# A change to a kernel

A Trainium2 kernel in Tile. Each change is traced through the code before it is run; then its result is given, and at the end why.

## The inputs

From the reference program:

~~~python
D_MODEL = 1024
BATCH = 1
SEQ = 2048
DEPTH = 1
GRID_W = 64
CTX_LEN = 256
N_MIXERS = 2
N_A_LAYERS = (DEPTH + N_MIXERS - 1) // N_MIXERS
N_B_LAYERS = DEPTH // N_MIXERS
EPS = 1e-6
HG_EXPAND = 128
HG_HEADS = D_MODEL // HG_EXPAND
HG_DK = HG_EXPAND
HG_DV = D_MODEL // HG_HEADS
HG_F = HG_HEADS * HG_DK
CHUNK = 64
D_RNN = D_MODEL
LRU_BLOCKS = 4
LRU_BW = D_RNN // LRU_BLOCKS
LRU_CONV_W = 4
LRU_C = 8.0
D_FF = 2816
FFN_CONV_W = 3
kernel_name = "hybrid_hgrn2_rglru_convffn_prefix_dit"
_drawn_inputs = setup_inputs
def setup_inputs(seed: int = 0) -> dict:
    key = jax.random.key(seed)
    ks = iter(jax.random.split(key, 32))
    nrm = lambda shape, s: jax.random.normal(next(ks), shape, jnp.float32) * s
    D = D_MODEL
    a0 = jax.random.uniform(next(ks), (N_B_LAYERS, 2, D_RNN), jnp.float32, 0.9, 0.999)
    sig = a0 ** (1.0 / LRU_C)
    lam = jnp.log(sig) - jnp.log1p(-sig)
    return {
        "x": nrm((BATCH, SEQ, D), 1.0),
        "c": nrm((BATCH, D), 1.0),
        "ctx": nrm((BATCH, CTX_LEN, D), 1.0),
        "c_ctx": nrm((D,), 1.0),
        "w_ada": nrm((DEPTH, D, 6 * D), D ** -0.5),
        "b_ada": nrm((DEPTH, 6 * D), 0.02),
        "norm_g": 1.0 + nrm((DEPTH, 2, D), 0.02),
        "hg_w_in": nrm((N_A_LAYERS, D, 5 * D), D ** -0.5),
        "hg_lb_logits": nrm((N_A_LAYERS + 1, 2, HG_F), 0.1),
        "hg_gnorm": 1.0 + nrm((N_A_LAYERS, HG_DV), 0.02),
        "hg_w_out": nrm((N_A_LAYERS, D, D), D ** -0.5),
        "lru_w_in": nrm((N_B_LAYERS, D, 2 * D_RNN), D ** -0.5),
        "lru_conv_w": nrm((N_B_LAYERS, LRU_CONV_W, D_RNN), LRU_CONV_W ** -0.5),
        "lru_conv_b": nrm((N_B_LAYERS, D_RNN), 0.02),
        "lru_wa": nrm((N_B_LAYERS, 2, LRU_BLOCKS, LRU_BW, LRU_BW), LRU_BW ** -0.5),
        "lru_ba": nrm((N_B_LAYERS, 2, D_RNN), 0.02),
        "lru_wx": nrm((N_B_LAYERS, 2, LRU_BLOCKS, LRU_BW, LRU_BW), LRU_BW ** -0.5),
        "lru_bx": nrm((N_B_LAYERS, 2, D_RNN), 0.02),
        "lru_lambda": lam,
        "lru_w_out": nrm((N_B_LAYERS, D_RNN, D), D_RNN ** -0.5),
        "ffn_w_up": nrm((DEPTH, D, 2 * D_FF), D ** -0.5),
        "ffn_conv_w": nrm((DEPTH, FFN_CONV_W, 2 * D_FF), FFN_CONV_W ** -0.5),
        "ffn_conv_b": nrm((DEPTH, 2 * D_FF), 0.02),
        "ffn_w_down": nrm((DEPTH, D_FF, D), D_FF ** -0.5),
        "final_g": 1.0 + nrm((D,), 0.02),
    }
def setup_inputs(seed=0):
    import zlib
    import numpy as np
    out = dict(_drawn_inputs(seed))
    spreads = {}
    factors = {'ctx': 8.0,
     'c_ctx': 6.804,
     'norm_g': 3.368,
     'hg_lb_logits': 8.0,
     'hg_gnorm': 4.748,
     'ffn_conv_b': 5.261,
     'final_g': 2.82}
    for name, (base, spread) in spreads.items():
        noise = np.random.default_rng([zlib.crc32(name.encode()), seed]).standard_normal(out[name].shape)
        drawn = base * np.exp(spread * noise) if base else spread * noise
        out[name] = __import__('jax').numpy.asarray(drawn.astype(out[name].dtype))
    for name, factor in factors.items():
        out[name] = (out[name] * factor).astype(out[name].dtype)
    return out
~~~

## The kernel

This version passes the check below. Parts that the changes do not touch are left out, as marked.

~~~python
import heapq
import numpy as np
from contextlib import ExitStack, contextmanager
import concourse.bass as bass
import concourse.tile as tile
import concourse.bacc as bacc
from concourse import mybir
from concourse.bass_utils import run_bass_kernel_spmd
F32 = mybir.dt.float32
F32R = mybir.dt.float32r
BF16 = mybir.dt.bfloat16
U32 = mybir.dt.uint32
AF = mybir.ActivationFunctionType
OP = mybir.AluOpType
# ... lines 15 to 17 left out
D = 1024
T = 2048
TC = 256
NH = 8
KT = 8
# ... lines 23 to 29 left out
V_C, V_CC, V_NG, V_LB, V_GN, V_BA, V_N = 0, 8, 16, 32, 64, 65, 113
V_CW, V_CB = 0, 132
V_CN = 176
UT = 4
NS = 4 * UT
SEG = 33
def body(ctx, tc, a, out):
    nc = tc.nc
    pe, act, dve, pool, sp = nc.tensor, nc.scalar, nc.vector, nc.gpsimd, nc.sync
    cst = ctx.enter_context(tc.tile_pool(name="cst", bufs=1))
    dr = ctx.enter_context(tc.tile_pool(name="dr", bufs=1, space=DRAM))
    m_rows = [dr.tile([1, D], F32, name=f"m_row{i}") for i in range(4)]
    stash = [dr.tile([128, 4, NH, 128], F32, name=f"stash{i}") for i in range(NT)]
    wsc_d = [dr.tile([128, D], F32, name=f"wsc{k}") for k in range(KT)]
    lat_d = [dr.tile([128, D], F32, name=f"lat{i}") for i in range(NT)]
    vec = cst.tile([128, V_N], F32, name="vec")
    sp.dma_start(vec, a["vecs"])
# ... lines 47 to 54 left out
    def rms_scale(dst, ss, n, width):
        dve.tensor_scalar(dst, ss, 1.0 / width, EPS, OP.mult, OP.add)
        pool.tensor_tensor(dst, dst, mhalf[:, 0:n], OP.pow)
    def split(h, l, src):
        i = act.activation(h, src, AF.Copy)
        j = dve.tensor_tensor(l, src, h.bitcast(F32), OP.subtract)
        return i.ins, j.ins
    @contextmanager
    def behind_of(pair):
        with tc.issue_after(pair[0]), tc.issue_after(pair[1]):
            yield
# ... lines 66 to 75 left out
    def normalize(xt, junk, stp, on_act=False):
        ss = stp.tile([128, 1], F32, name="ss", tag="ss", bufs=2)
        rs = stp.tile([128, 1], F32, name="rs", tag="rs", bufs=2)
        act.activation(junk, xt, AF.Square, accum_out=ss)
        rms_scale(rs, ss, 1, D)
        if on_act:
            act.activation(xt, xt, AF.Copy, scale=rs)
        else:
            dve.tensor_scalar(xt, xt, rs, None, OP.mult)
    def transpose_mod(xt, hm, g, psp, A, B, tag, bufs, on_act):
        tp = psp.tile([128, 4, 128], F32, name="tp", tag=tag, bufs=bufs)
        for j in range(4):
            k = g * 4 + j
            pe.transpose(tp[:, j, :], xt[:, k * 128:(k + 1) * 128], ident)
        for j in range(4):
            k = g * 4 + j
            if on_act:
                act.activation(hm[:, k, :], tp[:, j, :], AF.Identity, bias=B[:, k:k + 1],
                               scale=A[:, k:k + 1])
            else:
                dve.tensor_scalar(hm[:, k, :], tp[:, j, :], A[:, k:k + 1], B[:, k:k + 1],
                                  OP.mult, OP.add)
# ... lines 98 to 107 left out
    gp = pool_(c1, "gp", 2)
# ... lines 109 to 119 left out
    def put_tok(hm, t, kh):
        b = lp.tile([128, 2, 4, 128], F32R, name="stg", tag="stg", bufs=1)
        split(b[:, 0], b[:, 1], hm[:, 4 * kh:4 * kh + 4])
# ... lines 123 to 126 left out
    def load_w(h, ty):
        raw = rawp.tile([128, D], F32, name="raw", tag="raw")
        sp.dma_start(raw, a["w_in"][h, ty])
        w = wp.tile([128, 2, KT, 128], F32R, name="w", tag="w")
        split(w[:, 0], w[:, 1], raw.rearrange("p (k n) -> p k n", k=KT))
        return w
    def new_hm():
        return xp.tile([128, KT, 128], F32, name="hm", tag="hm", bufs=1)
    def load_x(xt, t, hm):
        x_tile(xt, t)
        normalize(xt, hm.rearrange("p k n -> p (k n)"), gp, on_act=True)
    HEAD0 = (2, 1, 3, 0)
    staged = {}
    def stage(t):
        tag = ("ke", "ke", "qp", "qp", "qi", "qi", "xt", "hm", "stg", "raw")[t + 2]
        p = {"xt": xp, "hm": xp, "stg": lp, "raw": rawp}.get(tag, gp)
        staged[t] = p.tile([128, D], F32, name="x0", tag=tag, bufs=1 if p in (xp, lp) else 2)
        x_tile(staged[t], t)
    def turn_tok(tp, ts, ks):
        for i, k in enumerate(ks):
            for j, t in enumerate(ts):
                pe.transpose(tp[:, i, j], staged[t][:, k * 128:(k + 1) * 128], ident)
    def modulated(hm, tp, k, m, on_act):
        if on_act:
            return act.activation(hm, tp, AF.Identity, bias=B1[m][:, k:k + 1], scale=A1[m][:, k:k + 1])
        return dve.tensor_scalar(hm, tp, A1[m][:, k:k + 1], B1[m][:, k:k + 1], OP.mult, OP.add)
    with ExitStack() as c0:
        p0s = pool_(c0, "p0s", space=PSUM)
        silv = sil.rearrange("p (two k) -> p k two", two=2)
        silp = gp.tile([128, KT, 32], F32, name="silp", tag="kt", bufs=2)
        tps = [p0s.tile([128, 2, 2, 128], F32, name="tp", tag=f"tp{g}", bufs=1) for g in range(2)]
        mp = p0s.tile([128, 512], F32, name="mps")
        mt = p0s.tile([128, 4, 128], F32, name="mt")
        tps += [p0s.tile([128, 2, 2, 128], F32, name="tp", tag=f"tp{g}", bufs=1) for g in (2, 3)]
        ada = [place(i, [128, 4, D], F32, "wada") for i in range(4)]
        junk = lp.tile([128, D], F32, name="junk", tag="stg", bufs=1)
        def ada_load(q, k, i):
            n = 2 * k + i
            q.dma_start(ada[n // 4][:, n % 4], a["w_ada"][k * 128:(k + 1) * 128, i * D:(i + 1) * D])
        def raw_w(ty):
            raw = rawp.tile([128, D], F32, name="raw", tag="raw")
            sp.dma_start(raw, a["w_in"][0, ty])
            return raw
        head0 = {}
        def split_head0(ty, raw):
# ... lines 172 to 190 stand in the diff
        late_junk = place(2, [128, D], F32, "junk")
        for k in range(KT):
            for c in range(4):
                n = 2 * k + c // 2
# ... lines 195 to 207 stand in the diff
        for i in (1, 0):
            dve.tensor_tensor(by_k(A1[i]), mv[:, 2:4, :, i], by_k(vec[:, V_BA + 8:V_BA + 16]), OP.add)
            dve.tensor_tensor(by_k(B1[i]), mv[:, 0:2, :, i], by_k(vec[:, V_BA:V_BA + 8]), OP.add)
            dve.scalar_tensor_tensor(A1[i], A1[i], 1.0, vec[:, V_NG:V_NG + 8], OP.add, OP.mult)
        hmc = [gp.tile([128, 2, 2, 128], F32, name="hm", tag="gv"[g % 2], bufs=2) for g in range(4)]
        def evict_ctx(g):
            return [modulated(hmc[g][:, i], tps[g][:, i], 2 * g + i, 1, i == 0).ins for i in range(2)]
        def split_ctx(g):
            b = cxt[:, g // 2, :, :, 2 * (g % 2):2 * (g % 2) + 2]
            return split(b[:, :, 0], b[:, :, 1], hmc[g].rearrange("p k s n -> p s k n"))
        made = evict_ctx(0)
        order = [(evict_ctx, 1), (split_ctx, 0), (evict_ctx, 2), (split_ctx, 1), (split_head0, 1),
                 (evict_ctx, 3), (split_ctx, 2), (split_ctx, 3)]
        for f, g in order:
# ... lines 222 to 238 stand in the diff
        e2 = lbw[:, 1, 0:32].rearrange("p (a b) -> p a b", a=2)
        pool.memset(eb, float(np.e))
        dve.tensor_tensor(mx, l0, l1, OP.max)
        dve.tensor_tensor(e2[:, 0], l0, mx, OP.subtract)
        dve.tensor_tensor(e2[:, 1], l1, mx, OP.subtract)
        e2f = e2.rearrange("p a b -> p (a b)")
        pool.tensor_tensor(e2f, eb, e2f, OP.pow)
        dve.tensor_tensor(mx, e2[:, 0], e2[:, 1], OP.add)
        dve.reciprocal(mx, mx)
        dve.tensor_tensor(lb, e2[:, 0], mx, OP.mult)
        dve.tensor_tensor(oml, e2[:, 1], mx, OP.mult)
    def gate_row(g, i, bias_col, p=rawp):
        sp.dma_start(g, m_rows[i].to_broadcast([128, D]))
        b = p.tile([128, D], F32, name="raw", tag="raw")
        sp.dma_start(b, a["b_ada"][:, bias_col:bias_col + D].to_broadcast([128, D]))
        dve.tensor_tensor(g, g, b, OP.add)
    wos = {}
    def w_out_part(v, k):
        i = 2 * (k // 4) + (v == "l")
        if i not in wos:
            wos[i] = place(i, [128, 4, D], F32R, "wo")
        return wos[i][:, k % 4]
    q4s = [slice(q4 * 4, (q4 + 1) * 4) for q4 in range(2)]
    def heads_core(kq, o_, t, oi_tile, small_tile, between=(), urgent=False):
        between = list(between)
        ss, rs = small_tile("ss8"), small_tile("rs8")
        ois = []
        for hs in q4s:
            oi = oi_tile()
            for j in range(4):
                h = hs.start + j
                pe.matmul(oi[:, j], kq[:, 1, h], Sb[:, h], start=True, stop=True)
            ois.append(oi)
        for hs, oi in zip(q4s, ois):
            o = o_[:, hs]
            dve.tensor_tensor(o, o, oi, OP.add)
            if between:
                between.pop(0)()
            act.activation(oi, o, AF.Square)
        def forward(hs):
            for h in hs:
                dve.scalar_tensor_tensor(Sb[:, h], Sb[:, h], decb[:, h, t:t + 1],
                                         kq[:, 0, h], OP.mult, OP.add)
        forward(range(0, 4) if urgent else range(NH))
        for hs, oi in zip(q4s, ois):
            dve.tensor_reduce(ss[:, hs], oi, AX.X, OP.add)
        if between:
            between.pop(0)()
        rms_scale(rs, ss, NH, 128)
# ... lines 288 to 290 left out
        dve.tensor_tensor(o, o, rs[:, 0:4, None].to_broadcast([128, 4, 128]), OP.mult)
        for h in range(4, NH):
            act.activation(o_[:, h], o_[:, h], AF.Copy, scale=rs[:, h:h + 1])
    def heads_turn(o_, g_, gh, gl, tp_tile):
        for hs in q4s:
            tp = tp_tile()
            for j in range(4):
                pe.transpose(tp[:, j], o_[:, hs.start + j], ident)
            dve.tensor_tensor(tp, tp, g_[:, hs], OP.mult)
            split(gh[:, hs], gl[:, hs], tp)
    first_out = []
    def mixer_scan():
# ... lines 303 to 335 left out
        clock = [0]
        agenda = []
        def at(when, f):
            heapq.heappush(agenda, (when, len(asked), f))
            asked.append(when)
# ... lines 341 to 344 left out
        def tick():
            clock[0] += 1
            run(clock[0])
        def step(z, w, r, k):
# ... lines 349 to 351 left out
            pe.matmul(z, w[:, 1, k], h, start=False, stop=k == KT - 1, skip_group_check=True)
            tick()
        def acc(z, w, rs):
            for k in range(KT):
                step(z, w, rs[k // 4], k)
# ... lines 357 to 361 left out
        def make_tok(t):
            got = []
            def load():
                got.append(xp.tile([128, D], F32, name="xt", tag="xt", bufs=1))
                got.append(new_hm())
                load_x(got[0], t, got[1])
# ... lines 368 to 370 left out
            return load, lambda: put(0), lambda: put(1)
        places = ("kv", "o", "tr")
        def unit_tok(u, k):
            tp = ps.tile([128, 1, UT, 128], F32, name="tp", tag=places[k % 3], bufs=1)
            turn_tok(tp, range(UT * u, UT * u + UT), (k,))
            hm = gp.tile([128, UT, 128], F32, name="hm", tag="g", bufs=2)
            modulated(hm, tp[:, 0], k, 0, k % 2 == 0)
            b = block(u, k // 4)[:, :, :, k % 4]
            return split(b[:, :, 0], b[:, :, 1], hm)
        def gates(d, h, u, z):
# ... lines 381 to 385 left out
            act.activation(F, F, AF.Identity, bias=lb[:, j:j + 1], scale=oml[:, j:j + 1])
        def swish(z, tag):
            x = gp.tile([128, UT, 128], F32, name=tag, tag=tag, bufs=2)
            act.activation(x, z, AF.Sigmoid)
            dve.tensor_tensor(x, z, x, OP.mult)
            return x
        def factors(h, u, t0, q):
# ... lines 393 to 395 left out
            S = gp.tile([128, 2, NS, SEG], F32, name="S", tag="S", bufs=1)[:, :, 0:ns]
            flat = lambda x: x.rearrange("p c t -> p (c t)")
            for d in range(2):
                dve.tensor_tensor_scan(flat(S[:, d]), flat(F[:, d]), flat(d1[:, 0:ns]), 0.0,
                                       OP.mult, OP.max)
            def mid(name, shape=(2, NS, 32), bufs=2):
                return gp.tile([128, *shape], F32, name=name, tag=name, bufs=bufs)
# ... lines 403 to 411 left out
            pool.tensor_tensor(pre[:, :, :, 2], pre[:, :, :, 1], tot[:, :, :, 1], OP.mult)
            pool.tensor_tensor(pre[:, :, :, 3], pre[:, :, :, 2], tot[:, :, :, 2], OP.mult)
            pool.tensor_tensor(sd, pre[:, :, :, 3], tot[:, :, :, 3], OP.mult)
            pool.tensor_copy(suf[:, :, :, 2], tot[:, :, :, 3])
            pool.tensor_tensor(suf[:, :, :, 1], suf[:, :, :, 2], tot[:, :, :, 2], OP.mult)
            pool.tensor_tensor(suf[:, :, :, 0], suf[:, :, :, 1], tot[:, :, :, 1], OP.mult)
            TBf = TB.rearrange("p r s g -> p r (s g)")
            def scaled(dst, src, w):
                w = w[..., None].to_broadcast(list(w.shape) + [32])
                dve.tensor_tensor(dst, src, w, OP.mult)
# ... lines 422 to 430 left out
            for d in range(2):
                Fr = flat(F[:, d])[:, ::-1]
                dve.tensor_tensor_scan(Fr, Fr, flat(d1)[:, ::-1], 1.0, OP.mult, OP.max)
# ... lines 434 to 437 left out
            dve.tensor_tensor(qp[:, 0], qv, F[:, 0, :, 1:SEG], OP.mult)
            dve.tensor_tensor(qp[:, 1], qv, F[:, 1, :, 32:0:-1], OP.mult)
# ... lines 440 to 454 left out
            dve.tensor_tensor(halves(qp, 1), halves(qp, 1), halves(rt, 1), OP.mult)
            kd = mid("kd", bufs=1)
            scaled(kd, ke, TBf[:, 0:4:3])
            dve.tensor_tensor(halves(ke, 0), halves(ke, 0), halves(rt, 0), OP.mult)
            return kd, sd, ke, qp, qi, qm, km
        def turned(kd, s0, n):
# ... lines 461 to 464 left out
            kt = gp.tile([128, 2, 2, 128], F32, name="kt", tag="kt", bufs=2)
            act.activation(kt[:, 0:n], tr, AF.Copy)
            return kt
        def values(z, n):
            vt = gp.tile([128, UT, 128], F32, name="vt", tag="vt", bufs=1)
            act.activation(vt[:, 0:n], z, AF.Copy)
            v = gp.tile([128, UT, 128], F32, name="v", tag="v", bufs=2)
            def turn():
# ... lines 473 to 475 left out
                act.activation(v[:, 0:n], tr, AF.Copy)
            return v, turn
        def context_state(h, kd, sd, v):
# ... lines 479 to 483 left out
            kb = gp.tile([128, 2, 128], F32, name="kb", tag="sk", bufs=2)
            act.activation(kb, kv[:, 0], AF.Copy)
            dve.tensor_copy(Sf[:, h], kv[:, 1, 0])
            dve.scalar_tensor_tensor(Sf[:, h], Sf[:, h], sd[:, 1, 1:2], kv[:, 1, 1],
                                     OP.mult, OP.add)
            dve.scalar_tensor_tensor(Sb[:, h], kb[:, 1], sd[:, 0, 0:1], kb[:, 0],
                                     OP.mult, OP.add)
# ... lines 491 to 494 left out
        def unit_steps(h, t0, made):
            kd, sd, ke, qp, qi, qm, km = made
            kts, states, vs = [], [], []
            at_ = gp.tile([128, UT, 128], F32, name="at", tag="at", bufs=2)
# ... lines 499 to 518 left out
            def stepped(p):
                if p == 0:
                    states.append(gp.tile([128, UT - 1, 128], F32, name="states", tag="states",
# ... lines 522 to 529 left out
                for i in range(1 if late else 2):
                    s = 2 * p + i
                    dve.scalar_tensor_tensor(st[s + 1], st[s], sd[:, 1, s:s + 1], kv[:, 1, i],
                                             OP.mult, OP.add)
                sk = gp.tile([128, 2, 128], F32, name="sk", tag="sk", bufs=2)
                act.activation(sk, kv[:, 0], AF.Copy)
# ... lines 536 to 542 left out
            def outputs(p):
# ... lines 544 to 556 left out
                so = gp.tile([128, 2, 128], F32, name="so", tag="so", bufs=2)
                act.activation(so[:, 0:n], o[:, 0:n], AF.Copy)
                for i in range(n):
                    q_.dma_start(stash[t0 + 2 * p + i][:, 2, h], so[:, i])
            def second():
                outputs(0)
                stepped(1)
            return scores, (vs.append, lambda: stepped(0), second, lambda: outputs(1))
        def keep_gate(h, t0, g):
            for i in range(UT):
                if is_late(h, t0 + i):
                    last_turn(g[:, i])
                else:
                    (act if h == NH - 1 and t0 >= HT else sp).dma_start(
                        stash[t0 + i][:, 3, h], g[:, i])
        spare = []
        def spare_raw():
            if not spare:
                spare.extend([hq.tile([128, 4, D], F32, name="spare", tag="cxt", bufs=1), 0])
            spare[1] += 1
            return spare[0][:, (spare[1] - 1) % 4]
# ... lines 578 to 596 stand in the diff
                    act.activation(row[:, n * 512:(n + 1) * 512], z, AF.Copy)
                sp.dma_start(m_rows[i], row)
                yield
        g1s = []
        def gate1():
# ... lines 602 to 612 stand in the diff
                p, tag = ((xp, "hm"), (xp, "xt"), (rawp, "raw"), (rawp, "raw"))[k]
                wraw[k] = p.tile([128, D], F32, name="wraw", tag=tag, bufs=1 if p is xp else 2)
            elif k % 2 == 0:
                w = wp.tile([128, 2, D], F32, name="wraw", tag="w")
                wraw[k], wraw[k + 1] = w[:, 0], w[:, 1]
            sp.dma_start(wraw[k], wsc_d[k])
        def split_out_weight(k):
            split(w_out_part("h", k), w_out_part("l", k), wraw[k])
        def load_top(hs):
            if not tops:
                tops.append(hq.tile([128, 4 * NH, 128], F32, name="top", tag="cxt", bufs=1))
                pool.tensor_copy(tops[0][:, 4 * (NH - 1):4 * (NH - 1) + 2], Sf[:, NH - 2:NH])
                gls.extend(p.tile([128, KT, 128], F32R, name="gh", tag=m, bufs=1)
                           for p, m in ((hp, "Sf"), (lp, "stg")))
            hs = slice(hs[0], hs[-1] + 1)
            for i in range(4):
# ... lines 629 to 638 stand in the diff
            r = slice(hs[0], hs[-1] + 1)
# ... lines 640 to 658 stand in the diff
            y = gp.tile([128, 2, 128], F32, name="y15", tag="so", bufs=2)
            act.activation(y[:, 0], o, AF.Square, accum_out=ss[:, 0:1])
            rms_scale(rs[:, 0:1], ss[:, 0:1], 1, 128)
            act.activation(y[:, 1], o, AF.Copy, scale=rs[:, 0:1])
            dve.scalar_tensor_tensor(Sb[:, h], Sb[:, h], decb[:, h, t:t + 1], last_kv[0][:, 1],
                                     OP.mult, OP.add)
            def turn():
                tp = ps.tile([128, 128], F32, name="tp", tag="tr")
                pe.transpose(tp, y[:, 1], ident)
                last_o.append(tp)
            at(clock[0] + 5, turn)
        def last_turn(g):
            h, tp = NH - 1, last_o[0]
            dve.tensor_tensor(tp, tp, g, OP.mult)
            split(gls[0][:, h], gls[1][:, h], tp)
            first_out.append(tuple(gls))
        rest = ada_rest()
        def head(g, h):
            w = head0 if g == h == 0 else {}
            def weight(ty):
                if ty not in w:
                    w[ty] = load_w(h, ty)
                return w[ty]
            t0 = [HT * g, HT * g + UT]
            first = g == h == 0
            made, vs, qs = {}, {}, {}
            if g == 0:
# ... lines 686 to 688 left out
                if first:
                    made_tok = []
                    for k in range(3):
                        at(clock[0] + 2 * k, lambda k=k: made_tok.append(unit_tok(0, k)))
                cv, turn = values(project(weight(3), None), 2)
                at(clock[0] + 2, turn)
                at(clock[0] + 6, lambda: context_state(h, ckd, csd, cv))
# ... lines 696 to 698 left out
            def query(u, after):
                q = swish(project(weight(0), u), "q")
                scores, made[u] = unit_steps(h, t0[u], factors(h, u, t0[u], q))
                at(clock[0] + after, scores)
            def value(u, after):
                v, turn = values(project(weight(3), u), UT)
                made[u][0](v)
                at(clock[0] + 2, turn)
                if after:
                    finish(u, after)
            def finish(u, after):
                for f, dt in zip(made[u][1:], after):
                    at(clock[0] + dt, f)
            def out_gate(u):
                keep_gate(h, t0[u], swish(project(weight(4), u), "g"))
            if first:
                zs = [ps.tile([128, UT, 128], F32, name="z", tag="pj", bufs=3) for _ in range(2)]
                def more(t):
                    with behind_of(made_tok[-1]):
                        normalize(staged[t], late_junk, gp)
                for i in range(UT):
                    at(clock[0] + 1 + 2 * i, lambda i=i: more(UT + i))
                for k in range(KT):
                    at(clock[0] + 10 + 2 * k, lambda k=k: unit_tok(1, k))
                for k in range(KT):
                    for d, z in enumerate(zs):
                        step(z, weight(2 - d), block(0, k // 4), k)
# ... lines 726 to 738 stand in the diff
                out_gate(1)
                return
            gate(0)
            query(0, 16)
            gate(1)
            last = g == 1 and h == NH - 1
            query(1, 13 if last else 14)
            if last:
                weight(4)
                for k in range(4):
                    at(clock[0] + 2 + k, lambda k=k: load_out_weight(k))
            value(0, (4, 7, 10) if last else (5, 9, 13))
            if last:
                for n, k in enumerate((4, 5, 6, 7)):
                    at(clock[0] + n, lambda k=k: load_out_weight(k))
                value(1, (3, 5, 7))
                out_gate(0)
                for k in range(4):
                    at(clock[0] + 1 + 2 * k, lambda k=k: split_out_weight(k))
            else:
                out_gate(0)
                value(1, (5, 9, 13))
            out_gate(1)
        for g in range(2):
            for h in range(NH):
                if g == 0 and 2 <= h < 6:
                    for n in range(2):
                        for i, f in enumerate(make_tok(HT + 2 * (h - 2) + n)):
                            at(clock[0] + 8 + 44 * n + 8 * i, f)
                if g == 1 and h == 0:
                    for u in range(2):
                        for kh in range(2):
                            del tok[u, kh]
                            sp.dma_start(block(u, kh).bitcast(F32), tok_d[u][kh])
                if g == 1 and h < NH - 2:
                    for i in range(6):
                        at(clock[0] + 4 + 13 * i, lambda: next(rest, None))
                if g == 1 and h == 2:
                    at(clock[0] + 2, gate1)
# ... lines 778 to 790 stand in the diff
            split_out_weight(k)
    mixer_scan()
    c1.close()
    A2, B2 = small("A2"), small("B2")
    sh2, sc2 = small("sh2"), small("sc2")
    def mrow_T(i):
        return m_rows[i].rearrange("o (k p) -> p (o k)", p=128)
    sp.dma_start(sh2, mrow_T(1))
    sp.dma_start(sc2, mrow_T(2))
    dve.tensor_tensor(B2, sh2, vec[:, V_BA + 24:V_BA + 32], OP.add)
    dve.tensor_tensor(A2, sc2, vec[:, V_BA + 32:V_BA + 40], OP.add)
    dve.scalar_tensor_tensor(A2, A2, 1.0, vec[:, V_NG + 8:V_NG + 16], OP.add, OP.mult)
    RIGHT = ("B11", "T2", "T1", "T3", "B21", "B22", "T4")
    EARLY = ("B11", "B21", "B22")
    LEFT = {"B11": "A11", "T2": "S2", "T1": "S1", "T3": "S3", "B21": "A12", "B22": "S4", "T4": "A22"}
    RH = [128, HJ, 2, 4, 128]
    rhs_d = [{n: dr.tile(RH, F32, name=f"rhs{h}{n}") for n in RIGHT} for h in range(2)]
    NC = NFF // 2
    m_d = [[dr.tile([128, NC, HT, 128], F32, name=f"m{i}{k}") for k in range(2)] for i in range(2)]
# ... lines 810 to 825 left out
    def split_w(p, src, tag, bufs):
        w = p.tile([128, 2, 4, 128], F32R, name="w", tag=tag, bufs=bufs)
        split(w[:, 0], w[:, 1], src)
# ... lines 829 to 832 left out
    ghl2 = qp.tile([128, 2, 2, KT, 128], F32R, name="ghl", tag="ghl", bufs=1)
# ... lines 834 to 854 left out
    class Pair:
        def __init__(self, half, c):
            self.half, self.c, self.w = half, c, {}
        def load(self):
            self.raw = [raw_up(b) for b in (self.c, NFF + self.c)]
            self.src = {"A11": self.raw[0][:, 0], "A12": self.raw[0][:, 1]}
# ... lines 861 to 865 left out
        def sums_in_place(self):
# ... lines 867 to 869 left out
            act.activation(v["A11"], v["S1"], AF.Copy)
            self.src = {"S3": v["A21"], "S4": v["A12"], "S1": v["A11"], "A22": v["A22"]}
        def split(self, n, w=None):
            if n in self.w:
                return
            if n == "S3" and n not in self.src:
                s3 = self.src["A21"]
                pool.tensor_tensor(s3, self.src["A11"], s3, OP.subtract)
                self.src[n] = s3
            if n == "S4" and n not in self.src:
                s2 = self.src["S2"]
                pool.tensor_tensor(s2, self.src["A12"], s2, OP.subtract)
                self.src[n] = s2
            if w is None:
                w = wp.tile([128, 2, 4, 128], F32R, name="w", tag="w", bufs=RING)
            split(w[:, 0], w[:, 1], self.src[n])
            self.w[n] = w
    begun, behind = [], []
    first = [Pair(1, q) for q in range(2)]
    def mixer_out(c3):
# ... lines 890 to 899 left out
        def heads(t, between=()):
            if t:
                load_stash(0, 2, t - 1)
            kq, o_ = kqs2[:, t % 2], outs(t)
            heads_core(kq, o_, t, lambda: ps.tile([128, 4, 128], F32, name="oi", tag="oi"),
                       lambda n: wk.tile([128, NH], F32, name=n, tag=n), between, t == NT - 2)
        def heads_T(t):
            gh, gl = [ghl2[:, t % 2, i] for i in range(2)]
            heads_turn(outs(t), gates(t), gh, gl,
                       lambda: ps.tile([128, 4, 128], F32, name="tp", tag="tr", bufs=4))
            return gh, gl
        def residual(n, lat, gh, gl, between={}):
            cs = slice(n * 512, (n + 1) * 512)
            y = ps.tile([128, 512], F32, name="y", tag="y")
            for k in range(KT):
                pe.matmul(y, gh[:, k], w_out_part("h", k)[:, cs], start=k == 0, stop=False)
                pe.matmul(y, gh[:, k], w_out_part("l", k)[:, cs], start=False, stop=False)
                pe.matmul(y, gl[:, k], w_out_part("h", k)[:, cs], start=False, stop=k == KT - 1)
                if k in between:
                    between[k]()
            dve.tensor_tensor(lat[:, cs], lat[:, cs], y, OP.add)
        def norm_steps(lat, xn):
            ss = wn.tile([128, 1], F32, name="ss", tag="ss")
            rs = wn.tile([128, 1], F32, name="rs", tag="rs")
            act.activation(xn, lat, AF.Square, accum_out=ss)
            return (lambda: rms_scale(rs, ss, 1, D),
                    lambda: None,
                    lambda: dve.tensor_scalar(xn, lat, rs, None, OP.mult))
        odd, last_put = [], []
        def put(n, t, src):
            half, j = t // HT, t % HT // 2
            if half == 1 and n in EARLY:
                split(rhs[n][:, j, 0], rhs[n][:, j, 1], src)
# ... lines 933 to 938 left out
            split(w[:, 0], w[:, 1], src)
            act.dma_start(rhs_d[half][n][:, j], w.bitcast(F32))
        def norm2(t, xn, on_act=True):
            hm = wn.tile([128, KT, 128], F32, name="hm", tag="hm", bufs=3)
# ... lines 943 to 968 left out
        def load_lat(t):
            lat = wn.tile([128, D], F32, name="lat", tag="lat")
            sp.dma_start(lat, a["x"][t * 128:(t + 1) * 128])
            return lat
        def turn():
            gs.append(heads_T(t - 1))
            if t > 1:
                load_stash(3, 1, t - 2)
            if t > 2:
                load_stash(2, 1, t - 3)
        next_lat = load_lat(NT - 1)
        for t in range(NT - 1, -1, -1):
            lat = next_lat
            steps = ()
            if prev is not None:
                xn = wn.tile([128, D], F32, name="xn", tag="xn", bufs=1)
                steps = norm_steps(prev, xn)
            if 1 < t < NT - 1:
                heads(t - 2, steps)
            else:
                for f in steps:
                    f()
            if t:
# ... lines 992 to 998 stand in the diff
                load_rhs(1, "T2")
                for p in first:
                    p.load()
            if t == 0:
                for q, p in enumerate(first):
                    p.split("A11", hp.tile([128, 2, 4, 128], F32R, name="w", tag=("Sf", "Sb")[q],
                                           bufs=1))
                norm2(1, xn)
            residual(1, lat, *g)
            if t == NT - 1:
                turn()
                heads(t - 2)
                sp.dma_start(conv[:, 0:V_CN], a["conv"])
            if t == 0:
                load_rhs(1, "T1")
            if prev is not None and t:
                norm2(t + 1, xn)
            sp.dma_start(lat_d[t], lat)
            prev = lat
        xn = wn.tile([128, D], F32, name="xn", tag="xn", bufs=1)
# ... lines 1019 to 1023 left out
        for q, p in enumerate(first):
            p.split("A12", pl[0][:, q])
        for q, p in enumerate(first):
            p.sums(dve, *[pl[1][:, q, i].bitcast(F32) for i in range(2)])
        for q, p in enumerate(first):
            p.split("S2", pl[0][:, 2 + q])
        al = []
        for q, p in enumerate(first):
# ... lines 1032 to 1034 left out
            act.activation(u2, z, AF.Copy)
            al.append((z, u2))
        for q, p in enumerate(first):
# ... lines 1038 to 1040 left out
            act.activation(cols(ug, 0), z, AF.Copy)
# ... lines 1042 to 1062 left out
    class Middle:
# ... lines 1064 to 1076 left out
        def tap(self, i, k):
# ... lines 1078 to 1080 left out
            if k == 1:
                self.edges(i)
                self.r[i] = wk.tile([128, UW], F32, name="r", tag=f"r{i}")
                act.activation(self.r[i][:, n], x, AF.Identity, scale=cw,
                               bias=conv[:, V_CB + b:V_CB + b + 1])
            else:
                r = self.r[i][:, n]
                dve.scalar_tensor_tensor(r, x, cw, r, OP.mult, OP.add)
                if i == 0 and k == 2:
                    act.activation(r, r, AF.Silu)
        def out(self):
            n = self.n
            g, v = self.r[0][:, n], self.r[1][:, n]
            dve.tensor_tensor(v, g, v, OP.mult)
# ... lines 1095 to 1127 left out
    def right_split(s, src):
        w = wp.tile([128, 2, 512], F32R, name="wd", tag="w", bufs=RING)
        split(w[:, 0], w[:, 1], src)
# ... lines 1131 to 1139 left out
    def down_begin(i):
# ... lines 1141 to 1153 left out
        if 12 <= i:
            split(*lefts[i - 12], first_raw[i - 8])
# ... lines 1156 to 1161 left out
    def prepare(g):
# ... lines 1163 to 1165 left out
        for p in pairs[:q + 1]:
            if id(p) not in loaded:
                loaded.add(id(p))
                p.load()
                p.sums(pool, *[wk.tile([128, 4, 128], F32, name=n, tag=n) for n in ("s1", "s2")])
        pairs[q].split(LEFT[n])
# ... lines 1172 to 1180 left out
    for g, (half, s, n, q, pairs) in enumerate(todo):
# ... lines 1182 to 1185 left out
        if n == "B11":
# ... lines 1187 to 1189 left out
            act.activation(u2s[q], z, AF.Copy)
# ... lines 1191 to 1203 left out
        elif n == "B21":
# ... lines 1205 to 1207 left out
            act.activation(cols(ugs[q], 0), z, AF.Copy)
# ... lines 1209 to 1228 left out
    def gate_rows():
        gt = h2p.tile([128, 3, D], F32, name="gt", tag="rB11", bufs=1)
        g2, fg, b = [gt[:, k] for k in range(3)]
        sp.dma_start(g2, m_rows[3].to_broadcast([128, D]))
        sp.dma_start(b, a["b_ada"][:, 5 * D:].to_broadcast([128, D]))
        sp.dma_start(fg, a["final_g"].to_broadcast([128, D]))
# ... lines 1235 to 1242 left out
    def load_left(s):
        ph, c = divmod(s, NC)
# ... lines 1245 to 1256 left out
    def left_split(s, width, src, **kw):
# ... lines 1258 to 1263 left out
        split(h, l, src)
# ... lines 1265 to 1272 left out
    def load_right(s):
        ph, c = divmod(s, NC)
# ... lines 1275 to 1279 left out
        raw = []
# ... lines 1281 to 1291 left out
    def make_right(s, raw):
        ph, c = divmod(s, NC)
# ... lines 1294 to 1305 left out
    def gate2(dh, v):
        dve.tensor_tensor(v, v, st["g2"][:, dh * 512:(dh + 1) * 512], OP.mult)
    def residual2(t, dh, v):
        cs = slice(dh * 512, (dh + 1) * 512)
        lat = wk.tile([128, 512], F32, name="latd", tag="latd", bufs=3)
        sp.dma_start(lat, lat_d[t][:, cs])
        gate2(dh, v)
        dve.tensor_tensor(v, v, lat, OP.add)
# ... lines 1314 to 1316 left out
    def finish(t, vs):
        ss = wk.tile([128, 1], F32, name="ssf", tag="ssf", bufs=2)
        rs = wk.tile([128, 1], F32, name="rsf", tag="rsf", bufs=2)
        dve.tensor_tensor(ss, sums[:, 0, t:t + 1], sums[:, 1, t:t + 1], OP.add)
        rms_scale(rs, ss, 1, D)
        for i, v in enumerate(vs):
            cs = slice(i * 512, (i + 1) * 512)
            dve.scalar_tensor_tensor(v, v, rs, st["fg"][:, cs], OP.mult, OP.mult)
            sp.dma_start(out[t * 128:(t + 1) * 128, cs], v)
    def phase_end(ph, ys):
        for j, z in enumerate(ys):
            if ph == 0:
                act.activation(P[:, j], z, AF.Copy)
            elif ph == 1:
                act.activation(X[:, j], z, AF.Copy)
                later.append(lambda j=j: dve.tensor_tensor(X[:, j], P[:, j], X[:, j], OP.subtract))
            elif ph == 2:
                act.activation(V[:, j], z, AF.Copy)
                later.append(lambda j=j: residual2(2 * j, 1, V[:, j]))
            elif ph == 3:
# ... lines 1337 to 1339 left out
                act.activation(w, z, AF.Copy)
# ... lines 1341 to 1353 left out
            else:
                dve.tensor_tensor(X[:, j], X[:, j], z, OP.add)
                def c21(j=j):
                    square(2 * j + 1, 0, X[:, j])
                    finish(2 * j + 1, (X[:, j], st["c22", j]))
# ... lines 1359 to 1363 left out
    def ahead(s):
# ... lines 1365 to 1373 left out
    for s in range(N):
        ph, c = divmod(s, NC)
# ... lines 1376 to 1387 left out
        if s >= 2:
            ahead(s)
# ... lines 1390 to 1402 left out
    for s in range(N, N + NC):
        ahead(s)
# ... lines 1405 to 1411 left out
    for i, (j, cs) in enumerate(pieces):
# ... lines 1413 to 1421 left out
        if cs.start:
# ... lines 1423 to 1425 left out
            finish(2 * j, (P[:, j], v))
def layout(x, c, ctx, c_ctx, w_ada, b_ada, norm_g, hg_w_in, hg_lb_logits, hg_gnorm, hg_w_out,
# ... lines 1428 to 1433 left out
    w_in = f(hg_w_in)[0].reshape(KT, 128, 5, NH, 128).transpose(3, 2, 1, 0, 4).reshape(NH, 5, 128, D)
    w_up = f(ffn_w_up)[0].reshape(KT, 128, 2 * NFF, 128).transpose(2, 1, 0, 3).reshape(2 * NFF, 128, D)
    arrs = {"x": f(x)[0], "ctx": f(ctx)[0], "vecs": vecs, "conv": conv, "w_ada": f(w_ada)[0], "b_ada": f(b_ada),
            "w_in": w_in, "w_out": f(hg_w_out)[0], "w_up": w_up, "w_down": f(ffn_w_down)[0],
            "final_g": f(final_g).reshape(1, D)}
    return {n: np.ascontiguousarray(v) for n, v in arrs.items()}
def kernel(**inputs):
# ... lines 1441 to 1444 left out
    out = nc.dram_tensor("out_0_dram", (T, D), F32, kind="ExternalOutput").ap()
# ... lines 1446 to 1449 left out
    return r.results[0]["out_0_dram"].reshape(1, T, D)
~~~

## The check

Each version is built for the chip and then run in the instruction-level simulator with its race detector on. The run must end, and the outputs must be finite and agree with the reference within bounds. A version can fail by a data race, a semaphore race, a deadlock, NaN or inf, wrong values, a read of memory that it has not written, or a refusal by the build. The simulator fills memory that was never written with NaN and refuses most reads of bytes that still belong to an earlier tile. Tile gives a tile its slot at its first write; tiles of one tag take their slots in the order in which the code first writes them, while other ready work may be reordered; a deadlock over slots is found when the kernel is built.

## Change 1, to the kernel above

~~~diff
--- before.py
+++ after.py
@@ -172,19 +172,22 @@
             head0[ty] = w = wp.tile([128, 2, KT, 128], F32R, name="w", tag="w")
             return split(w[:, 0], w[:, 1], raw.rearrange("p (k n) -> p k n", k=KT))
         pool.memset(silp, 0.0)
+        stage(-2)
+        stage(-1)
         for k in range(2):
             ada_load(act, k, 0)
             ada_load(sp, k, 1)
         act.activation(sil, vec[:, V_C:V_C + 16], AF.Sigmoid)
         dve.tensor_tensor(sil, sil, vec[:, V_C:V_C + 16], OP.mult)
         dve.tensor_copy(silp[:, :, 0:2], silv)
+        head_raw = {}
         for k in range(2, KT):
-            if 2 <= k < 4:
-                stage(k - 4)
             ada_load(act, k, 0)
-            ada_load(act if k == KT - 1 else sp, k, 1)
-        head_raw = {ty: raw_w(ty) for ty in HEAD0[:2]}
-        for t in range(2):
+            ada_load(act if k >= KT - 2 else sp, k, 1)
+            if k == KT - 3:
+                head_raw[2] = raw_w(2)
+        head_raw[1] = raw_w(1)
+        for t in range(4):
             stage(t)
         for t in (-2, -1):
             normalize(staged[t], junk, gp)
@@ -195,13 +198,14 @@
                 pe.matmul(mp[32 * c:32 * c + 32], silp[:, k],
                           ada[n // 4][:, n % 4, c % 2 * 512:(c % 2 + 1) * 512],
                           start=k == 0, stop=k == KT - 1, skip_group_check=True)
+        made = split_head0(2, head_raw[2])
         m2 = gp.tile([128, 512], F32, name="m2", tag="q", bufs=2)
-        act.activation(m2, mp, AF.Copy)
+        with behind_of(made):
+            act.activation(m2, mp, AF.Copy)
         for j in range(4):
             pe.transpose(mt[:, j], m2[:, j * 128:(j + 1) * 128], ident)
         for g in range(4):
             turn_tok(tps[g], (-2, -1), (2 * g, 2 * g + 1))
-        split_head0(2, head_raw[2])
         mv = mt.rearrange("p j (c r) -> p c j r", c=4)
         def by_k(v):
             return v.rearrange("p (c j) -> p c j", c=2)
@@ -222,17 +226,14 @@
             with behind_of(made):
                 made = f(g, head_raw[1]) if f is split_head0 else f(g)
         head_raw[3] = raw_w(3)
-        stage(2)
-        stage(3)
         head_raw[0] = raw_w(0)
         for t in range(4, 8):
             stage(t)
         with behind_of(made):
-            for t in (0, 1):
+            for t in range(4):
                 normalize(staged[t], late_junk, gp)
-            split_head0(3, head_raw[3])
-            for t in (2, 3):
-                normalize(staged[t], late_junk, gp)
+                if t == 1:
+                    split_head0(3, head_raw[3])
         l0, l1 = vec[:, V_LB:V_LB + 16], vec[:, V_LB + 16:V_LB + 32]
         lbw = gp.tile([128, 2, 128], F32, name="lbw", tag="so", bufs=2)
         mx, eb = lbw[:, 0, 0:16], lbw[:, 0, 16:48]
@@ -578,19 +579,27 @@
         ones = small("ones", (128, 1))
         pool.memset(ones, 1.0)
         def ada_rest():
+            def load(n):
+                i, k = divmod(n, KT)
+                raw = spare_raw()
+                sp.dma_start(raw, a["w_ada"][k * 128:(k + 1) * 128, (2 + i) * D:(3 + i) * D])
+                return raw
+            ahead = load(0)
+            yield
             for i in range(4):
                 acc_ = xp.tile([128, D], F32, name="acc", tag="xt", bufs=1)
-                c = (2 + i) * D
                 for k in range(KT):
-                    raw = spare_raw()
-                    sp.dma_start(raw, a["w_ada"][k * 128:(k + 1) * 128, c:c + D])
+                    raw = ahead
+                    if KT * i + k + 1 < 4 * KT:
+                        ahead = load(KT * i + k + 1)
                     if k == 0:
                         dve.tensor_scalar(acc_, raw, sil[:, k:k + 1], None, OP.mult)
                     else:
                         dve.scalar_tensor_tensor(acc_, raw, sil[:, k:k + 1], acc_, OP.mult, OP.add)
                     if k < KT - 1:
                         yield
-                row = spare_raw()[0:1]
+                row = acc_[0:1]
+                yield
                 for n in range(2):
                     z = ps.tile([1, 512], F32, name="z", tag="pj", bufs=3)
                     pe.matmul(z, ones, acc_[:, n * 512:(n + 1) * 512], start=True, stop=True)
@@ -602,11 +611,12 @@
             g1 = xp.tile([128, D], F32, name="g1", tag="hm", bufs=1)
             gate_row(g1, 0, 2 * D)
             g1s.append(g1)
-        def out_scaled(k, then):
+        def out_scaled(k, now):
             raw = spare_raw()
             sp.dma_start(raw, a["w_out"][k * 128:(k + 1) * 128, :])
-            dve.scalar_tensor_tensor(raw, raw, vec[:, V_GN:V_GN + 1], g1s[0], OP.mult, OP.mult)
-            at(then, lambda: sp.dma_start(wsc_d[k], raw))
+            at(now + 8, lambda: dve.scalar_tensor_tensor(raw, raw, vec[:, V_GN:V_GN + 1], g1s[0],
+                                                         OP.mult, OP.mult))
+            at(now + 14, lambda: sp.dma_start(wsc_d[k], raw))
         wraw, tops, last_kv, last_o, gls = {}, [], [], [], []
         def load_out_weight(k):
             if k < 4:
@@ -629,10 +639,12 @@
                 sp.dma_start(top_part(i)[:, hs], stash[NT - 1][:, i, hs])
         def top_part(i):
             return tops[0][:, (NH - 1) * i:(NH - 1) * (i + 1)]
+        top_rs = {}
         def top_outputs(hs):
             n, t = len(hs), NT - 1
             kv, qb, o, g = [top_part(i) for i in range(4)]
             ss, rs = [gp.tile([128, NH], F32, name=m, tag=m, bufs=2) for m in ("ss8", "rs8")]
+            top_rs[hs] = rs
             oi = ps.tile([128, n, 128], F32, name="oi", tag="o")
             for j, h in enumerate(hs):
                 pe.matmul(oi[:, j], qb[:, h], Sb[:, h], start=True, stop=True)
@@ -640,19 +652,22 @@
             dve.tensor_tensor(o[:, r], o[:, r], oi, OP.add)
             for j, h in enumerate(hs):
                 act.activation(oi[:, j], o[:, h], AF.Square, accum_out=ss[:, j:j + 1])
+            rms_scale(rs[:, 0:n], ss[:, 0:n], n, 128)
             for h in hs:
                 dve.scalar_tensor_tensor(Sb[:, h], Sb[:, h], decb[:, h, t:t + 1], kv[:, h],
                                          OP.mult, OP.add)
-            rms_scale(rs[:, 0:n], ss[:, 0:n], n, 128)
+        def top_scaled(hs):
             for j, h in enumerate(hs):
-                act.activation(o[:, h], o[:, h], AF.Copy, scale=rs[:, j:j + 1])
+                o = top_part(2)[:, h]
+                act.activation(o, o, AF.Copy, scale=top_rs[hs][:, j:j + 1])
         def top_turned(hs):
             r = slice(hs[0], hs[-1] + 1)
             tp = ps.tile([128, len(hs), 128], F32, name="tp", tag="tr")
             for j, h in enumerate(hs):
                 pe.transpose(tp[:, j], top_part(2)[:, h], ident)
-            dve.tensor_tensor(tp, tp, top_part(3)[:, r], OP.mult)
-            split(gls[0][:, r], gls[1][:, r], tp)
+            g = top_part(3)[:, r]
+            dve.tensor_tensor(g, tp, g, OP.mult)
+            split(gls[0][:, r], gls[1][:, r], g)
         def last_out(o):
             h, t = NH - 1, NT - 1
             ss, rs = [gp.tile([128, NH], F32, name=m, tag=m, bufs=2) for m in ("ss8", "rs8")]
@@ -726,13 +741,14 @@
                     if k + 3 < KT:
                         made_tok.append(unit_tok(0, k + 3))
                     if k == 3:
-                        split_head0(0, head_raw[0])
+                        with behind_of(made_tok[-1]):
+                            split_head0(0, head_raw[0])
                 for d, z in enumerate(zs):
                     gates(d, h, 0, z)
                 query(0, 24)
                 value(0, ())
                 gate(1)
-                finish(0, (3, 6, 9))
+                finish(0, (3, 7, 11))
                 query(1, 18)
                 value(1, (16, 20, 24))
                 out_gate(0)
@@ -778,13 +794,14 @@
                 if g == 1 and 2 <= h < 6:
                     for i in range(2):
                         at(clock[0] + 24 + 40 * i,
-                           lambda k=2 * (h - 2) + i, t=clock[0] + 30 + 40 * i: out_scaled(k, t))
+                           lambda k=2 * (h - 2) + i, t=clock[0] + 24 + 40 * i: out_scaled(k, t))
                 if g == 1 and h >= NH - 2:
                     c, hss = clock[0], ((0, 1, 2, 3), (4, 5)) if h < NH - 1 else ((NH - 2,),)
                     at(c + 8 if h < NH - 1 else c + 14, lambda hss=hss: load_top(sum(hss, ())))
                     for i, hs in enumerate(hss):
-                        at(c + 34 + 12 * i, lambda hs=hs: top_outputs(hs))
-                        at(c + 42 + 12 * i, lambda hs=hs: top_turned(hs))
+                        at(c + 34 + 14 * i, lambda hs=hs: top_outputs(hs))
+                        at(c + 42 + 14 * i, lambda hs=hs: top_scaled(hs))
+                        at(c + 46 + 14 * i, lambda hs=hs: top_turned(hs))
                 head(g, h)
         run(1 << 30)
         for k in range(4, KT):
@@ -992,7 +1009,7 @@
                 next_lat = load_lat(t - 1)
             g = gs.pop(0)
             if t == NT - 1:
-                residual(0, lat, *g, between={KT - 1: lambda: heads(t - 1)})
+                residual(0, lat, *g, between={3: lambda: heads(t - 1)})
             else:
                 residual(0, lat, *g, between={KT - 1 if t == NT - 2 else 1: turn} if t else {})
             if t == 1:
~~~

### Trace

1. Hunks in the diff's order.
 - Prologue: `stage(-2)`, `stage(-1)`, `raw_w(2)`, `raw_w(1)` and `stage(2)`, `stage(3)` are issued earlier (tags "ke", "raw", "qi"); the last `w_ada` loads change queue.
 - `split_head0(2, ...)` moves ahead of the `m2` eviction, which goes behind it.
 - Tail of the prologue: `normalize` runs over `range(4)`, with `split_head0(3)` after t == 1.
 - `ada_rest`: one-ahead load, new yields, `row = acc_[0:1]` (tags "cxt", "xt", DRAM `m_rows`).
 - `out_scaled`: the scale goes to now+8, the store to now+14.
 - `top_outputs`/`top_scaled`/`top_turned`: the scaling is split off, and the product goes to SBUF.
 - First head: `behind_of` round `split_head0(0)`; `finish` offsets change.
 - Agenda: new arguments for `out_scaled`, 14-tick spacing for the top heads.
 - `mixer_out`: `heads(t - 1)` goes after k = 3 instead of k = 7 for t = 15.

2. Prologue slots. `stage` indexes its tag tuple by t + 2: -2 and -1 take "ke", 0 and 1 "qp", 2 and 3 "qi", then "xt", "hm", "stg", "raw". Each gp tag has bufs=2 and gets two tiles. Does an earlier "qi" displace something? The printed prologue tiles use "kt", "q", "g", "v", "so", "ss" and "rs", so "qi" is free. "stg" holds `junk`, whose last use is `normalize` for -2 and -1; `stage(6)` comes after that in the code, so its first write can wait for the release.

3. "raw" order is now 2, 1, 3, 0, then `stage(7)`. If it has two slots, as `stage` passes bufs=2, `raw_w(3)` waits for `split_head0(2)`, which depends only on its own DMA and a "w" slot. `raw_w(0)` waits for `split_head0(1)`, which is in `order` before it. `stage(7)` waits for `split_head0(3)`, which needs only its raw and a "w" slot. The "w" bufs value is left out, but the order of "w" tiles is still 2, 1, 3, 0. No cycle appears.

4. Does `head_raw` have its keys before use? k == KT - 3 = 5 lies in range(2, 8), so key 2 is set; key 1 is set right after; keys 3 and 0 are set before their splits. `made` from `split_head0(2)` is a pair of instructions, and `behind_of(made)` places the ACT copy to `m2` behind the ACT part of the split. That split does not use `mp`, so no circle forms.

5. `split_head0(0)` behind `made_tok[-1]`: at k == 3 the append for `unit_tok(0, 6)` has just run, so the last pair belongs to block 6. Its transposes use staged tokens 0 to 3 and tags "kv", "o" or "tr"; none needs `head0[0]`, which is first used by `query(0, 24)`. Progress is not blocked by the printed lines.

6. `ada_rest` buffers. `spare_raw` rotates four slots of one tile. `ahead` lives from one call to the next, about 13 ticks. In that time at most the next load and an `out_scaled` come in. An `out_scaled` slot lives 14 ticks from offset 24 (or 64); the call at 30 (or 69) takes at most one more. Four later allocations do not fall inside a lifetime, so no slot's contents are replaced before use.

7. `row = acc_[0:1]` aliases the accumulator. n = 0: the matmul reads `acc_[:, 0:512]`, then ACT writes row columns 0:512. n = 1: the matmul reads columns 512:1024, untouched by the first write, and then they are overwritten. Tile orders each write after the read as a WAR dependency. Values hold.

8. How many calls does the generator now need? Call 1 does `ahead = load(0)` and stops at the first new `yield`. For each i, k = 0 to 6 each end in `yield` (7 calls); k = 7 passes `if k < KT - 1` and stops at the `yield` after `row = acc_[0:1]` (8th call); the matmuls, copies and `sp.dma_start(m_rows[i], row)` run in the 9th call, ending at the last `yield`. So row i is stored in call 1 + 9(i + 1): 10, 19, 28, 37. The old form stored it in call 8(i + 1): 8, 16, 24, 32.

9. How many calls are made? `if g == 1 and h < NH - 2` with NH = 8 gives h = 0 to 5, and `for i in range(6)` gives six each: 36. Call 36 finishes k = 7 of i = 3 and stops before the row. Is there another caller? The agenda loop is printed in full up to `run(1 << 30)`, which only empties the agenda; the `for k in range(4, KT)` after it calls `split_out_weight`. `rest` is local to `mixer_scan`. The left-out lines of `head` (686 to 688, 696 to 698) lie in and just after the `if g == 0` setup and are unseen; the diff does not touch them, and nothing printed points to a call there. So `sp.dma_start(m_rows[3], row)` is never traced.

10. Is `m_rows[3]` read? `gate_rows` has `sp.dma_start(g2, m_rows[3].to_broadcast([128, D]))`, and `gate2` multiplies by `st["g2"]`. The DRAM tile `m_row3` has no other printed writer: rows 0 to 2 are written in calls 10, 19 and 28 and read by `gate1` and `mrow_T(1)`, `mrow_T(2)`. Row 0 comes at call 10, in h = 1 (calls 7 to 12), before `gate1` at h = 2, so that one is in time. Row 3 is read without having been written.

11. Remaining places. `out_scaled`: `g1s[0]` is made at h == 2 offset 2, before offset 32. Top heads: `top_rs[hs]` is filled at c + 34 and read at c + 42; "rs8" has two slots and the second group's tile starts at c + 48. `dve.tensor_tensor(g, tp, g, OP.mult)` has one PSUM input, within the limit of one that the Trainium skill's PSUM page gives for VectorE; the split then reads SBUF. `top_turned` follows `top_scaled` by four ticks, and the data dependency orders it.

12. `residual(0, ..., between={3: ...})` for t = 15: `heads(14)` opens groups in tag "oi" while the group in "y" is open. They are different PSUM tiles, hence different banks, and the same page says a `first_mm` clears only its own bank. The group in `y` continues undisturbed.

13. Weighing. The finding of steps 8 to 10 does not depend on the schedule: 36 calls against 37 needed, so the last modulation row never reaches DRAM, and the load of `g2` reads memory that was never written. Were it let through, NaN would follow in every output row, but the read comes first. Nothing else ranks beside it. The forecast is a read of unwritten memory at `m_rows[3]`.

Verdict before the run: it reads memory that it has not written, or goes out of bounds (chance of passing: 4 in 100).

### Result

The version produced NaN or inf.

~~~text
NonfiniteError: m_row3_63 has 131072 nan elements, 100%
~~~

## Trying a fix

Steps 8 to 10 found this: row 3 needs call 37 and only 36 are made. `m_row3_63` is `m_rows[3]`, and 131072 = 128 × 1024 elements is its broadcast read for `g2`. The repair supplies that call in head 6, leaving the new yields and earlier calls alone.

~~~diff
--- before.py
+++ after.py
@@ -787,6 +787,6 @@
                             del tok[u, kh]
                             sp.dma_start(block(u, kh).bitcast(F32), tok_d[u][kh])
-                if g == 1 and h < NH - 2:
-                    for i in range(6):
+                if g == 1 and h < NH - 1:
+                    for i in range(6 if h < NH - 2 else 1):
                         at(clock[0] + 4 + 13 * i, lambda: next(rest, None))
                 if g == 1 and h == 2:
~~~

Six heads of six calls and one call in head 6 make 37, so row 3 is stored before `gate_rows` reads it. The call stands at offset 4, where call 19 already put row 1 through the "pj" slots in a version that built. The accumulator's "xt" slot now stays taken into head 6, but the printed `wraw` takes it only in head 7. No new "cxt" slice is needed. A fault hidden behind the NaN remains possible. Chance of passing: 88 in 100.

The patched version passed the check.

The run confirms that one call in head 6 is enough: row 3 is written before `gate_rows` reads it, and no fault showed behind the NaN (the patched version was not run on a chip). The patch cures the fault. It keeps both new yields and the one-ahead load, and gives up only that the generator's work ends with head 5. The printed lines show no other place to mend.

## Why change 1 failed

A generator runs only as far as the calls of `next(rest, None)` drive it, which is plain arithmetic of the code. The passing kernel stored its rows in calls 8, 16, 24 and 32, so its 36 calls sufficed.

A chip would be harmed too (not run): no printed line that is reached writes that row, so `gate2` would multiply by a gate made from whatever that DRAM holds.

The trace in hindsight. Steps 8 to 10 decided it and hold. The result reports as nonfinite what step 13 calls "a read of unwritten memory".

Step 1 is false in listing `raw_w(1)` among those "issued earlier": it still follows the load loop. Step 1 is also false in "the last `w_ada` loads change queue": only the k = 6 load moves, since the k = 7 load was on `act` before. Step 6 is false in "from one call to the next, about 13 ticks": the load made at k = 7 for the next row is used two calls later, about 26 ticks; four slots still suffice.

Step 3 is false in saying that `split_head0(3)` "needs only its raw and a "w" slot": it stands inside `with behind_of(made):`, so it is also placed behind the pair from `split_ctx(3)`. That pair comes earlier in the code and does not use the raw tile, so no cycle forms.

Step 3 left the "w" bufs open, and step 9 left unseen lines of `head` open; the result settles the latter: no further call is there. Both versions built, so no deadlock over the "w" slots arose.

To carry over. When a change adds a `yield` to a generator driven a fixed number of times, count the resumptions needed up to its last write and compare them with the calls the driver makes.
